# A change to a kernel

A Trainium2 kernel in Tile for eight cores. Each change is traced through the code before it is run; then its result is given, and at the end why.

## The inputs

From the reference program:

~~~python
D_MODEL = 1024
BATCH = 1
SEQ = 1024
DEPTH = 1
D_MIX = D_MODEL
SC_WIDTH = D_MIX // 4
SC_GROUPS = 4
SC_KERNEL = 3
GDN_WIDTH = D_MIX // 2
GDN_HEADS = 4
GDN_HEAD_DIM = GDN_WIDTH // GDN_HEADS
GDN_CONV = 4
GDN_CHUNK = 64
SB_WIDTH = D_MIX - SC_WIDTH - GDN_WIDTH
SB_HEADS = 4
SB_HEAD_DIM = SB_WIDTH // SB_HEADS
SB_BLOCK = 128
D_FF = 256 * ((8 * D_MODEL // 3 + 255) // 256)
FFN_CONV = 3
NORM_EPS = 1e-6
SPLIT_SIZES = (SC_WIDTH, SC_WIDTH, SC_WIDTH,
               GDN_WIDTH, GDN_WIDTH, GDN_WIDTH, GDN_WIDTH, GDN_HEADS, GDN_HEADS,
               SB_WIDTH, SB_WIDTH, SB_WIDTH)
D_IN_PROJ = 3 * SC_WIDTH + 4 * GDN_WIDTH + 2 * GDN_HEADS + 3 * SB_WIDTH
kernel_name = 'hymba_style_conv_gdn_stickbreaking_hybrid'
_drawn_inputs = setup_float32
def setup_float32(seed: int = 0) -> dict:
    key = jax.random.key(0)
    ks = jax.random.split(key, 16)
    f32 = jnp.float32
    nrm = lambda k, shape: jax.random.normal(k, shape, f32)
    dt = jnp.exp(jax.random.uniform(ks[6], (DEPTH, GDN_HEADS), f32, np.log(1e-3), np.log(1e-1)))
    return {
        'x': nrm(ks[0], (BATCH, SEQ, D_MODEL)),
        'w_norm_mix': 1.0 + 0.02 * nrm(ks[1], (DEPTH, D_MODEL)),
        'w_mix_in': nrm(ks[2], (DEPTH, D_MODEL, D_IN_PROJ)) * D_MODEL ** -0.5,
        'w_sconv': nrm(ks[3], (DEPTH, SC_KERNEL, SC_WIDTH)) * SC_KERNEL ** -0.5,
        'w_gdn_conv': nrm(ks[4], (DEPTH, GDN_CONV, 3 * GDN_WIDTH)) * GDN_CONV ** -0.5,
        'gdn_a_log': jnp.log(jax.random.uniform(ks[5], (DEPTH, GDN_HEADS), f32, 1.0, 16.0)),
        'gdn_dt_bias': dt + jnp.log(-jnp.expm1(-dt)),
        'w_gdn_norm': 1.0 + 0.02 * nrm(ks[7], (DEPTH, GDN_HEAD_DIM)),
        'w_mix_out': nrm(ks[8], (DEPTH, D_MIX, D_MODEL)) * D_MIX ** -0.5,
        'w_norm_ffn': 1.0 + 0.02 * nrm(ks[9], (DEPTH, D_MODEL)),
        'w_ffn_up': nrm(ks[10], (DEPTH, D_MODEL, 2 * D_FF)) * D_MODEL ** -0.5,
        'w_ffn_conv': nrm(ks[11], (DEPTH, FFN_CONV, 2 * D_FF)) * FFN_CONV ** -0.5,
        'w_ffn_down': nrm(ks[12], (DEPTH, D_FF, D_MODEL)) * D_FF ** -0.5,
        'w_norm_final': 1.0 + 0.02 * nrm(ks[13], (D_MODEL,)),
    }
def setup_float32(seed=0):
    import zlib
    import numpy as np
    out = dict(_drawn_inputs(seed))
    spreads = {}
    factors = {'w_gdn_norm': 7.349, 'w_norm_ffn': 4.347, 'w_norm_final': 2.742}
    for name, (base, spread) in spreads.items():
        noise = np.random.default_rng([zlib.crc32(name.encode()), seed]).standard_normal(out[name].shape)
        drawn = base * np.exp(spread * noise) if base else spread * noise
        out[name] = __import__('jax').numpy.asarray(drawn.astype(out[name].dtype))
    for name, factor in factors.items():
        out[name] = (out[name] * factor).astype(out[name].dtype)
    return out
def setup_inputs():
    return {k: jnp.asarray(v).astype(jnp.bfloat16) for k, v in setup_float32(0).items()}
~~~

## The kernel

This version passes the check below. Parts that the changes do not touch are left out, as marked.

~~~python
import contextlib
import numpy as np
import ml_dtypes
import concourse.bass as bass
from concourse import mybir
from concourse.libnrt import (
    PhysicalAddress,
    get_dma_mask_from_physical,
    logical_to_physical_core_id,
)
BF = mybir.dt.bfloat16
F32 = mybir.dt.float32
ACTF = mybir.ActivationFunctionType
ALU = mybir.AluOpType
PSUM = bass.MemoryType.PSUM
POOL = mybir.EngineType.Pool
RG = [list(range(8))]
EPS = 1e-6
NEG = -1e30
def input_shard_spec():
    return {"w_ffn_down": (None, None, "hbm")}
def _phys(arm, rank):
    lg = arm.logical - arm.logical % 8 + rank
    return logical_to_physical_core_id(lg, arm.node_id_4, trn_type="TRN2")
def _route(arm, src, dst):
    ps, pd = _phys(arm, src), _phys(arm, dst)
    return PhysicalAddress.from_phys(pd), get_dma_mask_from_physical(ps, pd)
# ... lines 28 to 56 left out
SYNC = mybir.DependencyClass.Sync
ORD = {mybir.EngineType.PE, mybir.EngineType.Activation, mybir.EngineType.DVE}
NOSYNC = mybir.DependencyClass.NoSync
def _tables():
    P = 128
# ... lines 62 to 67 left out
    def blk(n):
        return np.where(i[:, None] // n == i[None, :] // n, 1.0, 0.0)
# ... lines 70 to 76 left out
    core = np.zeros((8, P, 16))
# ... lines 78 to 86 left out
def kernel(tc, ins, outs):
    nc = tc.nc
    V, A, G, T, S = nc.vector, nc.scalar, nc.gpsimd, nc.tensor, nc.sync
# ... lines 90 to 110 left out
    def dep(later, earlier, cls):
        tc.add_manual_dep(
            later.ins, earlier.ins.name, mybir.DependencyInfo(cls, mybir.DependencyReason.DATA), reason="order"
        )
    with contextlib.ExitStack() as st:
        cp = st.enter_context(tc.tile_pool(name="cp", bufs=1))
        wk2 = st.enter_context(tc.tile_pool(name="wk2", bufs=2))
        cur_pool = [cp]
        def sb(shape, dt, name, pool=None):
            return (pool or cur_pool[0]).tile(shape, dt, name=name)
        chm = tc.tile_pool(name="ch", bufs=1)
        ch = chm.__enter__()
        cur_pool[0] = ch
        e1m = tc.tile_pool(name="e1", bufs=1)
        e1 = e1m.__enter__()
        KV = sb([128, 3, 512], BF, "KV", cp)
        MB = sb([128, 3, 512], BF, "MB", cp)
        YB = sb([128, 4, 128], BF, "YB", cp)
        HO = sb([128, 8, 132], BF, "HO", cp)
        hs = sb([128, 8, 132], BF, "hs", cp)
        HL = sb([128, 2, 16], BF, "HL", cp)
        sqz = sb([128, 512], BF, "sqz")
        rowsA = sb([128, 3, 256], BF, "rowsA", e1)
        rowsS = sb([128, 128], BF, "rowsS", e1)
        rowsB = sb([128, 1408], BF, "rowsB", e1)
        sx = sb([128, 4], F32, "sx")
        mhalf = sb([128, 8], F32, "mhalf", cp)
# ... lines 138 to 149 left out
        V.memset(MB5[:, :, :, 128:256], 0.0)
        V.memset(sqz[:], 0.0)
        tb = sb([128, 12 * 128], BF, "tb", cp)
        tf = sb([128, 256], F32, "tf")
        tcore = sb([128, 16], F32, "tcore")
        xt = [sb([128, 1024], BF, f"xt{b}", e1) for b in range(2)]
        xh = sb([128, 1024], BF, "xh", e1)
        wmix = sb([128, 1024], BF, "wmix", e1)
        idt = sb([128, 128], BF, "idt", cp)
        alog = sb([128, 2], BF, "alog", e1)
        ea = sb([128, 2], F32, "ea")
        A.dma_start(out=wmix[:], in_=ins["w_norm_mix"][0:1, :].partition_broadcast(128))
        A.dma_start(out=idt[:], in_=bf_d[:, 0:128])
        for b in range(2):
            S.dma_start(out=xt[b][:], in_=x_d[bass.ds(pair_row + b * 128, 128), :])
        S.dma_start(out=xh[0:3, :], in_=x_d[bass.ds(halo_row, 3), :])
        S.dma_start(out=alog[:], in_=ins["gdn_a_log"][0:1, bass.ds(s2, 2)].partition_broadcast(128))
        S.dma_start(out=tcore[:], in_=core_d[bass.ds(pid, 1)].rearrange("a p f -> (a p) f"))
        gcv = ins["w_gdn_conv"][0].rearrange("k (j c) -> k j c", j=3)
        S.dma_start(out=rowsA[0:4], in_=gcv[:, :, bass.ds(s256, 256)])
        def wload(name, start, width, dyn):
            t = sb([128, 8, width], BF, "w_" + name, e1)
            S.dma_start(out=t[:], in_=win[:, :, bass.ds(dyn + start, width)])
            return t
        wg = sb([128, 8, 2, 2], BF, "wg", e1)
        wgd = win[:, :, 2816:2824].rearrange("p k (y h) -> p k y h", y=2)
        for y in range(2):
            S.dma_start(out=wg[:, :, y, :], in_=wgd[:, :, y, bass.ds(s2, 2)])
        w_k = wload("k", 1280, 256, s256)
        dtb = sb([128, 2], BF, "dtb", e1)
        S.dma_start(out=dtb[:], in_=ins["gdn_dt_bias"][0:1, bass.ds(s2, 2)].partition_broadcast(128))
        S.dma_start(out=tb[:], in_=bf_d[:, :])
        S.dma_start(out=tf[:], in_=f32_d[:, :])
        S.dma_start(out=rowsS[0:3, :], in_=ins["w_sconv"][0][:, bass.ds(s128, 128)])
# ... lines 184 to 188 left out
        w_z = wload("z", 2304, 256, s256)
        w_sc = [wload(f"sc{j}", 256 * j, 128, s128) for j in range(3)]
        fc = ins["w_ffn_conv"][0]
        S.dma_start(out=rowsB[0:3, :], in_=fc[:, bass.ds(s1408, 1408)])
        S.dma_start(out=rowsB[3:6, :], in_=fc[:, bass.ds(s1408 + 2816, 1408)])
        wgn = sb([128, 128], BF, "wgn")
        S.dma_start(out=wgn[:], in_=ins["w_gdn_norm"][0:1, :].partition_broadcast(128))
        wgh = sb([128, 128], BF, "wgh")
        xo = sb([128, 1024], BF, "xo", cp)
        S.dma_start(out=xo[:], in_=x_d[bass.ds(own_row, 128), :])
# ... lines 199 to 201 left out
        def load_after(gate, out, in_):
            d = S.dma_start(out=out, in_=in_)
            dep(d, gate, SYNC)
# ... lines 205 to 207 left out
        def load_wo(gate):
            for i, r0 in enumerate(wo_row[0] + wo_row[1]):
                load_after(gate, wo[:, i, :], wod[bass.ds(r0, 128), :])
        def load_wup(gate, j):
            w = 256 if j < 5 else 128
            for gv in range(2):
                load_after(
                    gate, wup[j][:, :, gv, :], wup_d[:, :, bass.ds(s1408 + gv * 2816 + j * 256, w)]
                )
        tbl = [tb[:, 128 * i : 128 * i + 128] for i in range(12)]
        _, nident, mlater, nones, trin, mstrict, mupinc, mb8 = tbl[:8]
        ident = idt[:]
        mlv = tbl[8:12]
        onesf = tf[:, 0:128]
        utf = tf[:, 128:256]
        def bc4(ap, n=4):
            return ap.unsqueeze(1).broadcast_to([128, n, 128])
        V.tensor_copy(
            MB5[:, :, :, 0:128], ident.unsqueeze(1).unsqueeze(1).broadcast_to([128, 3, 2, 128])
        )
        def rstd(dst, ss, n, scale, eps=EPS, np_=128):
            tmp = wk2.tile([128, 8], F32, name="rtmp")
            V.tensor_scalar(tmp[0:np_, 0:n], ss, scale, eps, ALU.mult, ALU.add)
            G.tensor_tensor(dst, tmp[0:np_, 0:n], mhalf[0:np_, 0:n], ALU.pow)
        def rsq(dst, ss, add, n=1, np_=128):
            tmp = wk2.tile([128, 8], F32, name="rtmp")
            V.tensor_scalar(tmp[0:np_, 0:n], ss, add, None, ALU.add)
            G.tensor_tensor(dst, tmp[0:np_, 0:n], mhalf[0:np_, 0:n], ALU.pow)
        pmp = st.enter_context(tc.tile_pool(name="pm", bufs=1, space=PSUM))
        def ps(tag, dt=F32, n=512):
            bufs = {"pj": 2, "g": 4, "sb": 2}[tag]
            return pmp.tile([128, n], dt, name=tag, tag=tag, bufs=bufs)
        def halves(out, in_, first):
            e = (A.copy, V.tensor_copy) if first else (V.tensor_copy, A.copy)
            e[0](out[:, 0], in_[:, 0])
            e[1](out[:, 1], in_[:, 1])
        def warm(lhs, n, tag="pj"):
            o = ps(tag)
            for _ in range(n):
                T.matmul(o[:], lhsT=lhs, rhs=wz[:, 0:512], start=True, stop=True)
        hT = sb([128, 8, 260], BF, "hT", e1)
        scr = sb([128, 1024], BF, "scr", cp)
        xw = [sb([128, 1024], BF, f"xw{b}", e1) for b in range(2)] + [xh]
        dgr = [sb([128, 128], BF, f"dgr{b}", e1) for b in range(3)]
        rx = sb([128, 4], F32, "rx")
        order = tc.manual_schedule(engines=ORD)
        order.__enter__()
        warm(wz[:, 0:128], 16)
        warm(wz[:, bass.ds(t512, 128)], 1)
        A.activation(tiny[:, 4:5], tiny[:, 5:6], ACTF.Softplus)
        def spread(b, evs, tag):
            dst = hT[:, :, 4 + 128 * b : 132 + 128 * b]
            for n in range(2):
                tp = ps(tag)
                for k in range(4):
                    kk_ = 4 * n + k
                    T.matmul(
                        tp[:, k * 128 : (k + 1) * 128], lhsT=xw[b][:, kk_ * 128 : (kk_ + 1) * 128],
                        rhs=dgr[b][:], start=True, stop=True,
                    )
                evs[n](dst[:, 4 * n : 4 * n + 4, :], tp[:].rearrange("p (k t) -> p k t", k=4))
        A.activation(scr[:], xt[0][:], ACTF.Square, accum_out=sx[:, 0:1])
        V.tensor_tensor(xw[0][:], xt[0][:], wmix[:], ALU.mult)
        rsq(rx[:, 0:1], sx[:, 0:1], 1024 * EPS)
        A.activation(scr[:], xt[1][:], ACTF.Square, accum_out=sx[:, 1:2])
        V.tensor_tensor(xw[1][:], xt[1][:], wmix[:], ALU.mult)
        V.tensor_scalar(dgr[0][:], ident, rx[:, 0:1], 32.0, ALU.mult, ALU.mult)
        A.activation(scr[0:3, :], xh[0:3, :], ACTF.Square, accum_out=sx[0:3, 2:3])
        rsq(rx[:, 1:2], sx[:, 1:2], 1024 * EPS)
        V.tensor_scalar(dgr[1][:], ident, rx[:, 1:2], 32.0, ALU.mult, ALU.mult)
        rsq(rx[0:3, 2:3], sx[0:3, 2:3], 1024 * EPS, np_=3)
        spread(0, (V.tensor_copy, A.copy), "pj")
        V.tensor_tensor(xw[2][0:3, :], xh[0:3, :], wmix[0:3, :], ALU.mult)
        V.tensor_scalar(
            dgr[2][0:3, 0:3], ident[0:3, 0:3], rx[0:3, 2:3], tcore[0:3, 8:9], ALU.mult, ALU.mult
        )
        warm(wz[:, 0:128], 1, "sb")
        spread(1, (A.copy, V.tensor_copy), "g")
        warm(wz[:, 0:128], 5, "sb")
        G.tensor_tensor(ea[:], euler[:], alog[:], ALU.pow)
        tp = ps("g")
        tp3 = tp[:, 0:32].rearrange("p (k t) -> p k t", k=8)
        for k in range(8):
            T.matmul(
                tp3[:, k, 0:3], lhsT=xw[2][0:3, k * 128 : (k + 1) * 128], rhs=dgr[2][0:3, 0:3],
                start=True, stop=True,
            )
        V.tensor_copy(hT[:, :, 1:4], tp3[:, :, 0:3])
        cwg = sb([128, 3, 2, 4], F32, "cwg")
        tp = ps("g", BF, 1024)
        tp4 = tp[:, 0:24].rearrange("p (j h k) -> p j h k", j=3, h=2)
        for j in range(3):
            for h in range(2):
                T.transpose(tp4[:, j, h, :], rowsA[0:4, j, 128 * h : 128 * h + 128], ident[0:4, 0:4])
        V.tensor_copy(cwg[:], tp4)
        dg = sb([128, 3, 2, 4, 128], BF, "dg", e1)
        def proj(w, c0):
            pj = ps("pj")
            for k in range(8):
                T.matmul(
                    pj[:, 0:259], lhsT=w[:, k, c0 : c0 + 128], rhs=hT[:, k, 1:260],
                    start=(k == 0), stop=(k == 7),
                )
            return pj
        def proj_u(w, h):
            pj = proj(w, 128 * h)
            u = wk2.tile([128, 259], BF, name="u", bufs=4)
            A.copy(u[:], pj[:, 0:259])
            return u
        def conv(cps, j, h, u):
            for k in range(4):
                T.matmul(
                    cps[:, 256 * h : 256 * h + 256], lhsT=dg[:, j, h, k, :], rhs=u[:, k : k + 256],
                    start=(k == 0), stop=(k == 3),
                )
        def diag(e, j, h):
            for k in range(4):
                e.tensor_scalar(dg[:, j, h, k, :], ident, cwg[:, j, h, k : k + 1], None, ALU.mult)
        def sq4(name, bufs=None):
            return ch.tile([128, 4, 128], BF, name=name, bufs=bufs)
        def pair(t, g):
            return t[:, 2 * g : 2 * g + 2, :]
        s_v = sb([128, 4], F32, "s_v")
        s_w = sb([128, 4], F32, "s_w")
        nekd = sb([128, 4], F32, "nekd")
        du, dE = sq4("du"), sq4("dE")
        KVr = sb([128, 4, 256], BF, "KVr")
        nKd = sq4("nKd")
        PT, qe, zw, nET, Bs = (sq4(n) for n in ("PT", "qe", "zw", "nET", "Bs"))
        vT, qT = sq4("vT"), sq4("qT")
        zs = sb([128, 2, 256], BF, "zs")
        YT = sb([128, 2, 4, 128], BF, "YT", cp)
        WU = sb([128, 4, 256], BF, "WU")
        W = WU[:, :, 0:128]
        U = WU[:, :, 128:256]
        MM = sb([128, 2, 2, 128], BF, "MM")
        M0t = sb([128, 2, 128], BF, "M0t")
        mbm = sb([128, 512], BF, "mbm")
        cw = sb([128, 11, 8], F32, "cw", cp)
        c_q = sb([128, 4], F32, "c_q")
        c_q2 = sb([128, 4], F32, "c_q2")
        cws = sb([128, 4], F32, "cws")
        sp = sb([128, 8, 512], BF, "sp")
        KVk = KV[:].rearrange("p s (y b t) -> p s y b t", y=2, b=2)
        kvm = sb([128, 512], BF, "kvm")
        kT = sq4("kT")
        own = kvm[:].rearrange("p (y b t) -> p y b t", y=2, b=2)
        q1 = sqz[:].rearrange("p (h q) -> p h q", h=2)[:, :, 128:256]
        def i4(t):
            return t[:].rearrange("p (i t) -> p i t", i=4)
        def bcs(ap):
            return ap.unsqueeze(2).broadcast_to([128, 4, 128])
        def acc2(g, terms):
            o = ps("g", F32, 256)
            for c in range(2):
                i = 2 * g + c
                for n, (lhs, rhs) in enumerate(terms):
                    T.matmul(
                        o[:, 128 * c : 128 * c + 128],
                        lhsT=lhs[:, i, :] if lhs.shape[1] == 4 else lhs,
                        rhs=rhs[:, i, :] if rhs.shape[1] == 4 else rhs,
                        start=(n == 0), stop=(n == len(terms) - 1),
                    )
            return o[:].rearrange("p (i t) -> p i t", i=2)
        def ev(n, out, in_):
            (A.copy if n % 2 == 0 else V.tensor_copy)(out, in_)
        def chain():
            S2t, N2, N2t, F4, Yt = (sq4(n) for n in ("S2t", "N2", "N2t", "F4", "Yt"))
            Cl = [sq4(f"C{l}") for l in range(4)]
            X, Xt = sq4("X", 2), sq4("Xt", 2)
            for g in range(2):
                ev(g, pair(S2t, g), acc2(g, [(ident, ident), (N, ident)]))
            yield
            for g in range(2):
                ev(g, pair(N2, g), acc2(g, [(nident, N), (S2t, N)]))
                ev(g + 1, pair(N2t, g), acc2(g, [(N, nident), (N, S2t)]))
            V.tensor_tensor(Cl[0][:], L[:], bc4(mlv[0]), ALU.mult)
            yield
            for g in range(2):
                V.tensor_tensor(pair(F4, g), acc2(g, [(N2t, N2)]), bc4(ident, 2), ALU.add)
                ev(0, pair(Yt, g), acc2(g, [(ident, S2t), (N2, S2t)]))
            V.tensor_tensor(Cl[1][:], L[:], bc4(mlv[1]), ALU.mult)
            yield
            for g in range(2):
                ev(g + 1, pair(Xt, g), acc2(g, [(F4, Yt)]))
                ev(g, pair(X, g), acc2(g, [(Yt, F4)]))
            yield
            for l in range(4):
                Z = sq4("Z", 2)
                Xn = sq4("X", 2) if l < 3 else None
                Xtn = sq4("Xt", 2)
                for g in range(2):
                    ev(g, pair(Z, g), acc2(g, [(Cl[l], Xt)]))
                if l < 2:
                    V.tensor_tensor(Cl[l + 2][:], L[:], bc4(mlv[l + 2]), ALU.mult)
                yield
                for g in range(2):
                    V.tensor_tensor(pair(Xtn, g), pair(Xt, g), acc2(g, [(X, Z)]), ALU.add)
                    if l < 3:
                        ev(0, pair(Xn, g), acc2(g, [(ident, X), (Z, X)]))
                X, Xt = Xn, Xtn
                yield
            for a in range(2):
                pw = ps("g")
                for c in range(2):
                    i = 2 * a + c
                    T.matmul(pw[:, 256 * c : 256 * c + 256], lhsT=Xt[:, i, :], rhs=KVr[:, i, :], start=True, stop=True)
                ev(a, WU[:, 2 * a : 2 * a + 2, :], pw[:].rearrange("p (c t) -> p c t", c=2))
            yield
            for a in range(2):
                pm1 = ps("g", F32, 256)
                for h in range(2):
                    o, i = pm1[:, 128 * h : 128 * h + 128], 2 * h + a
                    w = (nKd[:, i, :], W[:, i, :])
                    T.matmul(o, lhsT=ident, rhs=dE[:, i, :], start=True, stop=False)
                    T.matmul(o, lhsT=w[a], rhs=w[1 - a], start=False, stop=True)
                ev(a, MM[:, a].rearrange("p h t -> p (h t)"), pm1[:])
            for a in range(2):
                pb = ps("g", F32, 256)
                for c in range(2):
                    T.matmul(
                        pb[:, 128 * c : 128 * c + 128], lhsT=nKd[:, 2 * a + c, :], rhs=U[:, 2 * a + c, :],
                        start=True, stop=True,
                    )
                ev(a, Bs[:, 2 * a : 2 * a + 2, :].rearrange("p i t -> p (i t)"), pb[:])
            yield
            for h in range(2):
                pc = ps("g", F32, 256)
                T.matmul(pc[:, 0:128], lhsT=MM[:, 0, h, :], rhs=MM[:, 1, h, :], start=True, stop=True)
                T.matmul(pc[:, 128:256], lhsT=ident, rhs=Bs[:, 2 * h + 1, :], start=True, stop=False)
                T.matmul(pc[:, 128:256], lhsT=MM[:, 1, h, :], rhs=Bs[:, 2 * h, :], start=False, stop=True)
                ev(h, mbm[:, 256 * h : 256 * h + 256], pc[:])
            _exchange(
                tc, "mb", [MB[:]],
                lambda me: [
                    (r, MB[:, me // 2, :], mbm[:]) for r in range(8) if r % 2 == me % 2 and r > me
                ],
                [MB[:]],
            )
            mb_gate = G.tensor_copy(tiny[0:1, 1:2], MB[0:1, 0, 0:1])
            for j in (1, 2):
                load_wup(mb_gate, j)
            load_after(mb_gate, wnf[:], ins["w_norm_ffn"][0:1, :].partition_broadcast(128))
        def hq(ap):
            return ap.rearrange("p (h q) -> p h q", h=2)
        def keys(u):
            return own[:, 0, 1 - u, :] if u < 2 else KVk[:, (7 - u) // 2, 0, (7 - u) % 2, :]
        def vals(u):
            return own[:, 1, 1 - u, :] if u < 2 else KVk[:, (7 - u) // 2, 1, (7 - u) % 2, :]
        def zmm(u, stop):
            z = ps("sb")
            if u < 2:
                full = hq(z[:, 0:256]) if u == 0 else z[:]
                diagonal = full if u == 0 else hq(z[:])[:, :, 0:128]
                T.matmul(full, lhsT=keys(u), rhs=q1 if u == 0 else sqz[:], start=True, stop=False)
                T.matmul(
                    diagonal, lhsT=ident, rhs=mlater.unsqueeze(1).broadcast_to([128, 2, 128]),
                    start=False, stop=stop,
                )
            else:
                T.matmul(z[:], lhsT=keys(u), rhs=sqz[:], start=True, stop=stop)
            return z
        def bias(u):
            return 0.0 if u < 2 else tcore[:, (7 - u) // 2 : (7 - u) // 2 + 1]
        def wid(u):
            return 256 if u == 0 else 512
        rs = [None] * 8
        av_box = []
        def sums(u):
            t = wk2.tile([128, 512], BF, name="rs", bufs=6)
            if u == 1:
                G.tensor_copy(hq(t[:])[:, :, 0:128], hq(sp[:, 1, :])[:, :, 0:128])
                G.tensor_tensor(
                    hq(t[:])[:, :, 128:256], hq(sp[:, 1, :])[:, :, 128:256], hq(sp[:, 0, 0:256]), ALU.add
                )
            else:
                G.tensor_tensor(t[:], rs[u][:], sp[:, u, :], ALU.add)
            rs[u + 1] = t
        def soft(u):
            z = zmm(u, True)
            A.activation(sp[:, u, 0 : wid(u)], z[:, 0 : wid(u)], ACTF.Softplus, bias=bias(u))
            if 1 <= u < 7:
                sums(u)
        def expo(u):
            z = zmm(u, False)
            T.matmul(z[:, 0 : wid(u)], lhsT=trin, rhs=sp[:, u, 0 : wid(u)], start=False, stop=(u == 0))
            if u == 1:
                T.matmul(hq(z[:])[:, :, 128:256], lhsT=nones, rhs=hq(sp[:, 0, 0:256]), start=False, stop=True)
            elif u > 1:
                T.matmul(z[:], lhsT=nones, rhs=rs[u][:], start=False, stop=True)
            at = wk2.tile([128, 512], BF, name="at", bufs=3)
            A.activation(at[:, 0 : wid(u)], z[:, 0 : wid(u)], ACTF.Exp, bias=bias(u))
            return at
        def avmm(u, at):
            if not av_box:
                av_box.append(ps("pj"))
            av = av_box[0]
            for h in range(2):
                n, c = (128, 128) if u == 0 else (256, 0)
                T.matmul(
                    av[64 * h : 64 * h + 64, c : 256], lhsT=vals(u)[:, 64 * h : 64 * h + 64],
                    rhs=at[:, n * h : n * h + n], start=(u == 1), stop=(u == 7), skip_group_check=True,
                )
        def silu2(out, x, t):
            A.activation(t, x, ACTF.Tanh, scale=0.5)
            return lambda: V.scalar_tensor_tensor(out, t, 1.0, x, ALU.add, ALU.mult)
        def filler():
            pv = ps("pj")
            for b in range(2):
                for k in range(8):
                    T.matmul(
                        pv[:, 128 * b : 128 * b + 128], lhsT=hT[:, k, 4 + 128 * b : 132 + 128 * b],
                        rhs=w_sv[:, k, :], start=(k == 0), stop=(k == 7),
                    )
            A.copy(kvm[:, 256:512], pv[:, 0:256])
            _exchange(
                tc, "kv", [KV[:]],
                lambda me: [
                    (r, KV[:, me // 2, :], kvm[:]) for r in range(8) if r % 2 == me % 2 and r > me
                ],
                [KV[:]],
            )
            G.tensor_tensor(du[:], dsym[:], bc4(mupinc), ALU.mult)
            kv_gate = G.tensor_copy(tiny[0:1, 0:1], KV[0:1, 0, 0:1])
            load_wo(kv_gate)
            load_wup(kv_gate, 0)
            yield
            pj = proj(w_sq, 0)
            A.mul(sqz[0:64, 0:256], pj[0:64, 3:259], 0.125)
            A.mul(sqz[64:128, 256:512], pj[64:128, 3:259], 0.125)
            yield
            u0 = proj_u(w_v, 0)
            soft(0)
            yield
            u1 = proj_u(w_v, 1)
            V.tensor_tensor(s_w[:], s_l[:], eG[:], ALU.mult)
            V.tensor_scalar(nekd[:], ekd[:], -1.0, None, ALU.mult)
            soft(1)
            yield
            ktp = ps("pj", BF)
            for i in range(4):
                T.transpose(ktp[:, 128 * i : 128 * i + 128], kT[:, i, :], ident)
            soft(2)
            soft(3)
            V.tensor_tensor(KVr[:, :, 0:128], i4(ktp), bcs(s_w[:]), ALU.mult)
            yield
            u2 = proj_u(w_q, 0)
            V.tensor_tensor(nKd[:], i4(ktp), bcs(nekd[:]), ALU.mult)
            for i in range(4):
                G.tensor_scalar(dE[:, i, :], ident, eGC[:, i : i + 1], None, ALU.mult)
            G.tensor_scalar(wgh[:], wgn[:], 0.5, None, ALU.mult)
            soft(4)
            yield
            u3 = proj_u(w_q, 1)
            soft(5)
            V.scalar_tensor_tensor(s_v[:], beta[:], 0.5, rk[:], ALU.mult, ALU.mult)
            yield
            cv = ps("pj")
            conv(cv, 2, 0, u0)
            soft(6)
            yield
            conv(cv, 2, 1, u1)
            soft(7)
            A.activation(tiny[:, 6:7], tiny[:, 5:6], ACTF.Tanh)
            yield
            pz = ps("pj")
            def zproj(b):
                for k in range(8):
                    T.matmul(
                        pz[:, 256 * b : 256 * b + 256], lhsT=hT[:, k, 4 + 128 * b : 132 + 128 * b],
                        rhs=w_z[:, k, :], start=(k == 0), stop=(k == 7),
                    )
            zproj(0)
            late = silu2(vT[:].rearrange("p i t -> p (i t)"), cv[:], scr[:].bitcast(F32))
            yield
            late()
            cq = ps("sb")
            conv(cq, 0, 0, u2)
            yield
            conv(cq, 0, 1, u3)
            vtp = ps("pj", BF)
            for i in range(4):
                T.transpose(vtp[:, 128 * i : 128 * i + 128], vT[:, i, :], ident)
            for i in range(4):
                A.mul(KVr[:, i, 128:256], vtp[:, 128 * i : 128 * i + 128], s_v[:, i : i + 1])
            yield
            late = silu2(qT[:].rearrange("p i t -> p (i t)"), cq[:], utg[:].rearrange("p i t -> p (i t)"))
            zproj(1)
            yield
            late()
            late = silu2(zs[:].rearrange("p b c -> p (b c)"), pz[:], scr[:].bitcast(F32))
            scb = sb([128, 256], BF, "scb", e1)
            pj = proj(w_sc[0], 0)
            A.copy(scb[:], pj[:, 3:259])
            yield
            kq = ps("pj")
            for i in range(4):
                T.matmul(kq[:, 128 * i : 128 * i + 128], lhsT=kT[:, i, :], rhs=qT[:, i, :], start=True, stop=True)
            late()
            yield
            V.tensor_tensor(sqk[:, 1], qT[:], qT[:], ALU.mult)
            V.tensor_tensor(PT[:], i4(kq), du[:], ALU.mult)
            V.tensor_tensor(qe[:], qT[:], eGb[:], ALU.mult)
            scc = sb([128, 259], BF, "scc", e1)
            pj = proj(w_sc[1], 0)
            A.copy(scc[:], pj[:, 0:259])
            yield
            ssq = ps("pj")
            for i in range(4):
                T.matmul(ssq[:, i : i + 1], lhsT=sqk[:, 1, i, :], rhs=nones[:, 0:1], start=True, stop=True)
            rstd(c_q[:], ssq[:, 0:4], 4, -1.0, 4.0 * EPS)
            pj = proj(w_sc[2], 0)
            sch = sb([128, 259], BF, "sch", e1)
            V.tensor_tensor(sch[:], pj[:, 0:259], scc[:], ALU.mult)
            yield
            at = {1: expo(1)}
            tp = ps("pj", BF, 1024)
            T.transpose(tp[:, 0:3], rowsS[0:3, :], ident[0:3, 0:3])
            V.tensor_copy(cws[:, 0:3], tp[:, 0:3])
            sco = sb([128, 256], F32, "sco", e1)
            V.tensor_scalar(sco[:], sch[:, 3:259], cws[:, 2:3], None, ALU.mult)
            yield
            at[0] = expo(0)
            for k in (1, 0):
                V.scalar_tensor_tensor(
                    sco[:], sch[:, 1 + k : 257 + k], cws[:, k : k + 1], sco[:], ALU.mult, ALU.add
                )
            V.tensor_tensor(
                YT[:, :, 0, :], sco[:].rearrange("p (b t) -> p b t", b=2),
                scb[:].rearrange("p (b t) -> p b t", b=2), ALU.mult,
            )
            yield
            prev = [1, 0]
            for u in range(2, 8):
                at[u] = expo(u)
                p = prev.pop(0)
                avmm(p, at[p])
                prev.append(u)
                if u == 2:
                    V.tensor_tensor(
                        zw[:], zs[:].rearrange("p b (h c) -> p (b h) c", h=2), bc4(wgh[:]), ALU.mult
                    )
                    tp = ps("pj", BF, 1024)
                    for j in range(11):
                        T.transpose(tp[:, j * 8 : j * 8 + 6], rowsB[0:6, j * 128 : (j + 1) * 128], ident[0:6, 0:6])
                    V.tensor_copy(cw[:, :, 0:6], tp[:, 0:88].rearrange("p (j c) -> p j c", c=8)[:, :, 0:6])
                yield
            for p in prev:
                avmm(p, at[p])
            yield
            V.tensor_copy(YT[:, :, 3, :], av_box[0][:, 0:256].rearrange("p (b t) -> p b t", b=2))
            yield
        for j in (2, 0):
            for h in range(2):
                diag(G, j, h)
        gp = ps("g")
        for b in range(2):
            for k in range(8):
                T.matmul(
                    gp[:, 4 * b : 4 * b + 4], lhsT=hT[:, k, 4 + 128 * b : 132 + 128 * b],
                    rhs=wg[:, k].rearrange("p y h -> p (y h)"), start=(k == 0), stop=(k == 7),
                )
        gpv = gp[:, 0:8].rearrange("p (b y h) -> p y h b", b=2, y=2)
        ga = sb([128, 2, 2], F32, "ga")
        gb = sb([128, 2, 2], F32, "gb")
        gsp = sb([128, 2, 2], F32, "gsp")
        gg = sb([128, 4], F32, "gg")
        utg = sb([128, 4, 128], F32, "utg", e1)
        V.tensor_tensor(ga[:], gpv[:, 0], dtb[:].unsqueeze(2).broadcast_to([128, 2, 2]), ALU.add)
        A.activation(gsp[:], ga[:], ACTF.Softplus)
        A.activation(gb[:], gpv[:, 1], ACTF.Tanh, scale=0.5)
        u0 = proj_u(w_k, 0)
        diag(V, 1, 0)
        V.scalar_tensor_tensor(
            gg[:].rearrange("p (h b) -> p h b", h=2), gsp[:], -1.0,
            ea[:].unsqueeze(2).broadcast_to([128, 2, 2]), ALU.mult, ALU.mult,
        )
        for i in range(4):
            V.tensor_scalar(utg[:, i, :], utf, gg[:, i : i + 1], None, ALU.mult)
        diag(V, 1, 1)
        u1 = proj_u(w_k, 1)
        gcp = ps("g")
        T.matmul(gcp[:, 0:4], lhsT=utf, rhs=gg[:], start=True, stop=True)
        gbc = ps("g")
        T.matmul(gbc[:], lhsT=onesf, rhs=utg[:].rearrange("p i t -> p (i t)"), start=True, stop=True)
        gc = sb([128, 4], F32, "gc")
        ngc = sb([128, 4], F32, "ngc")
        V.tensor_copy(gc[:], gcp[:, 0:4])
        V.tensor_scalar(ngc[:], gcp[:, 0:4], -1.0, None, ALU.mult)
        beta = sb([128, 4], F32, "beta")
        V.tensor_scalar(beta[:], gb[:].rearrange("p h b -> p (h b)"), 0.5, 0.5, ALU.mult, ALU.add)
        cps = ps("sb")
        conv(cps, 1, 0, u0)
        conv(cps, 1, 1, u1)
        gbc3 = gbc[:].rearrange("p (i t) -> p i t", i=4)
        dif = utg
        dsym = sb([128, 4, 128], BF, "dsym")
        dl = sb([128, 4, 128], BF, "dl")
        def decay(g):
            for i in (2 * g, 2 * g + 1):
                A.activation(dif[:, i, :], gbc3[:, i, :], ACTF.Abs, bias=ngc[:, i : i + 1])
            A.activation(pair(dsym, g), pair(dif, g), ACTF.Exp, scale=-1.0)
        decay(0)
        V.tensor_tensor(pair(dl, 0), pair(dsym, 0), bc4(mstrict, 2), ALU.mult)
        th = scr[:].bitcast(F32)
        A.activation(th, cps[:], ACTF.Tanh, scale=0.5)
        V.scalar_tensor_tensor(
            kT[:].rearrange("p i t -> p (i t)"), th, 1.0, cps[:], ALU.add, ALU.mult
        )
        pj = proj(w_sk, 0)
        decay(1)
        A.copy(kvm[:, 0:256], pj[:, 3:259])
        sqk = sb([128, 2, 4, 128], BF, "sqk")
        V.tensor_tensor(sqk[:, 0], kT[:], kT[:], ALU.mult)
        V.tensor_tensor(pair(dl, 1), pair(dsym, 1), bc4(mstrict, 2), ALU.mult)
        gcl = sb([128, 4], F32, "gcl")
        ekd = sb([128, 4], F32, "ekd")
        eG = sb([128, 4], F32, "eG")
        eGC = sb([128, 4], F32, "eGC")
        eGb = sq4("eGb")
        V.tensor_copy(gcl[:], gbc3[:, :, 127])
        V.tensor_tensor(ekd[:], gcl[:], gc[:], ALU.subtract)
        fill = filler()
        next(fill)
        A.activation(eGb[:], gbc3, ACTF.Exp)
        A.activation(ekd[:], ekd[:], ACTF.Exp)
        A.activation(eG[:], gc[:], ACTF.Exp)
        A.activation(eGC[:], gcl[:], ACTF.Exp)
        A.activation(tiny[:, 6:7], tiny[:, 5:6], ACTF.Softplus)
        ssp = ps("g")
        for i in range(4):
            T.matmul(ssp[:, i : i + 1], lhsT=sqk[:, 0, i, :], rhs=nones[:, 0:1], start=True, stop=True)
        kk = ps("pj")
        for i in range(4):
            T.matmul(kk[:, 128 * i : 128 * i + 128], lhsT=kT[:, i, :], rhs=kT[:, i, :], start=True, stop=True)
        ssk = sb([128, 4], F32, "ssk")
        V.tensor_scalar(ssk[:], ssp[:, 0:4], -1.0, 4.0 * EPS, ALU.mult, ALU.add)
        s_l = sb([128, 4], F32, "s_l")
        V.reciprocal(s_l[:], ssk[:])
        V.tensor_tensor(s_l[:], s_l[:], beta[:], ALU.mult)
        next(fill)
        rk = sb([128, 4], F32, "rk")
        G.tensor_tensor(rk[:], ssk[:], mhalf[:, 0:4], ALU.pow)
        L = sq4("L")
        N = sq4("N")
# ... lines 753 to 760 left out
        def rest(n):
            for _ in range(n):
                next(fill, None)
# ... lines 764 to 778 left out
        for j in (1, 2):
# ... lines 780 to 782 left out
            dst = S2s[:] if j == 1 else Sst[:, :, 0, :]
            V.tensor_tensor(dst, pss[:, 0:256].rearrange("p (h c) -> p h c", h=2), MB5[:, j, :, 128:256], ALU.add)
            cur = dst
            rest(1)
# ... lines 787 to 789 left out
        V.tensor_tensor(
            Sst[:, :, 1, :], pss[:, 0:256].rearrange("p (h c) -> p h c", h=2),
            Bs[:].rearrange("p (h b) c -> p h b c", h=2)[:, :, 0, :], ALU.add,
        )
        rest(1)
# ... lines 795 to 801 left out
        for i in range(4):
            A.activation(scr[:, 0:128], po[:, 128 * i : 128 * i + 128], ACTF.Square, accum_out=so[:, i : i + 1])
        yg = sq4("yg")
        V.tensor_tensor(
# ... lines 806 to 814 left out
        for b in range(2):
            tp = ps("g", F32, 256)
            for h in range(2):
                i, c = 2 * h + b, 2 * b + h
                V.tensor_scalar(dfo[:, i, :], ident, fo[:, i : i + 1], None, ALU.mult)
                T.matmul(tp[:, 128 * h : 128 * h + 128], lhsT=yg[:, c, :], rhs=dfo[:, i, :], start=True, stop=True)
            A.copy(YT[:, b, 1:3, :], tp[:].rearrange("p (h t) -> p h t", h=2))
        for _ in fill:
            pass
        e1m.__exit__(None, None, None)
        chm.__exit__(None, None, None)
        cur_pool[0] = st.enter_context(tc.tile_pool(name="late", bufs=1, reuse_waits="tile"))
# ... lines 827 to 840 left out
        pmos = [ps("pj" if n < 2 else "sb") for n in range(4)]
        for n in range(4):
            sl = slice(256 * n, 256 * n + 256)
            T.matmul(pmos[n][:, 0:256], lhsT=ident, rhs=xo[:, sl], start=True, stop=False)
            for a in range(4):
# ... lines 846 to 849 left out
        for n in range(4):
            sl = slice(256 * n, 256 * n + 256)
            for a in range(4):
                T.matmul(pmos[n][:, 0:256], lhsT=YB[:, a, :], rhs=wo[:, 4 + a, sl], start=False, stop=(a == 3))
            A.activation(scr[:, sl], pmos[n][:, 0:256], ACTF.Square, accum_out=r2[:, n : n + 1])
            if n == 1:
                V.tensor_scalar(r2[:, 4:5], r2[:, 0:1], r2[:, 1:2], 1024 * EPS, ALU.add, ALU.add)
            if n == 2:
                V.tensor_tensor(r2[:, 4:5], r2[:, 4:5], r2[:, 2:3], ALU.add)
            if n == 3:
                rsq(r2[:, 5:6], r2[:, 3:4], r2[:, 4:5])
# ... lines 861 to 882 left out
        def hplan(me):
            if me % 2 == 1:
                out = [(r, HL[:, c, :], hlf) for r, c in ((me + 1, 1), (me + 2, 0)) if r < 8]
                return out + [(me - 1, HOf, hsf)]
            return [(me, HL[:, 0, :], hlf), (me + 1, HL[:, 1, :], hlf), (me + 1, HOf, hsf)]
# ... lines 888 to 893 left out
        def up_own(t):
            j, gv = t // 2, t % 2
            pu = ps("g" if t % 8 < 4 else ("sb" if t % 8 < 6 and t < 16 else "pj"))
            for k in range(8):
                T.matmul(
                    pu[:, 132:260], lhsT=wup[j // 2][:, k, gv, 128 * (j % 2) : 128 * (j % 2) + 128],
                    rhs=hs[:, k, 2:130], start=(k == 0), stop=(k == 7),
                )
            ups.append(pu)
# ... lines 903 to 927 left out
        CH = ((0, 4), (4, 8), (8, 10), (10, 11))
        HD = [sb([128, b - a, 256], BF, f"HD{a}") for a, b in CH]
        HP = [sb([128, b - a, 256], BF, f"HP{a}") for a, b in CH]
        OB = [[sb([128, 8, 129], F32, f"OB{b}{q}") for q in range(2)] for b in range(2)]
        OF = [sb([128, 4, 2, 2, 256], BF, f"OF{b}") for b in range(2)]
# ... lines 933 to 939 left out
        for j in range(11):
            gv_sb = []
            for gv in range(2):
# ... lines 943 to 953 left out
                t0 = wk2.tile([128, 2, 128], F32, name=f"t0{gv}")
                A.mul(t0[:], v[:, :, 2:130], cw[:, j, c + 2 : c + 3])
                t1 = wk2.tile([128, 2, 128], F32, name=f"t1{gv}")
                V.scalar_tensor_tensor(t1[:], v[:, :, 1:129], cw[:, j, c + 1 : c + 2], t0[:], ALU.mult, ALU.add)
                t2 = wk2.tile([128, 2, 128], BF, name=f"t2{gv}")
                V.scalar_tensor_tensor(t2[:], v[:, :, 0:128], cw[:, j, c : c + 1], t1[:], ALU.mult, ALU.add)
                gv_sb.append(t2)
            sg = wk2.tile([128, 2, 128], BF, name="sg")
# ... lines 962 to 968 left out
        acc = [[ps("sb" if b == 0 else "pj") for q in range(2)] for b in range(2)]
        def down(b, q, js, src=0, stop=False):
            for j in js:
                ci = next(i for i, (a, c) in enumerate(CH) if a <= j < c)
                hd = (HD, HP)[src][ci]
                off = t128[b if src == 0 else 1 - b]
                T.matmul(
                    acc[b][q][:, 0:256],
                    lhsT=hd[:].rearrange("p j t -> p (j t)")[:, bass.ds(off + 256 * (j - CH[ci][0]), 128)],
                    rhs=wdn[:, 11 * src + j, 256 * q : 256 * q + 256],
                    start=(j == 0 and src == 0), stop=(stop and j == js[-1]),
                )
# ... lines 981 to 1002 left out
        OM = [[sb([128, 129], F32, f"OM{b}{q}") for q in range(2)] for b in range(2)]
        ss = [sb([128, 8], F32, f"ss{b}") for b in range(2)]
        def send(b, q):
            sl = slice(256 * q, 256 * q + 256)
            V.tensor_tensor(x3[b][:, sl], X2[b][:, sl], acc[b][q][:, 0:256], ALU.add)
            A.activation(scr[:, sl], x3[b][:, sl], ACTF.Square, accum_out=OM[b][q][:, 128:129])
            V.tensor_tensor(OM[b][q][:, 0:128].bitcast(BF), x3[b][:, sl], wnl[:, sl], ALU.mult)
            _exchange(
                tc, f"o{b}{q}", [OB[b][q][:]],
                lambda me: [(0, OB[b][q][:, me, :], OM[b][q][:])] if me else [],
                [OB[b][q][:]],
            )
        def finish(b, cuts):
            sm = sb([128, 4], F32, f"sm{b}")
            V.tensor_tensor(ss[b][:, 0:1], OM[b][0][:, 128:129], OM[b][1][:, 128:129], ALU.add)
            V.tensor_tensor(ss[b][:, 1:8], OB[b][0][:, 1:8, 128], OB[b][1][:, 1:8, 128], ALU.add)
            V.tensor_tensor(sm[:], ss[b][:, 0:8:2], ss[b][:, 1:8:2], ALU.add)
            A.activation(sm[:], sm[:], ACTF.Sqrt, scale=1.0 / 1024, bias=epst[:])
            V.reciprocal(sm[:], sm[:])
# ... lines 1022 to 1025 left out
            for q in range(2):
                A.mul(OF[b][:, 0, 0, q, :], OM[b][q][:, 0:128].bitcast(BF), sm[:, 0:1])
                A.mul(OF[b][:, 0, 1, q, :], OB[b][q][:, 1, 0:128].bitcast(BF), sm[:, 0:1])
            with tc.If(pid == 0):
                for p0, p1 in cuts:
# ... lines 1031 to 1042 left out
~~~

## The check

Each version is built for the chip and then run in the instruction-level simulator with its race detector on. The run must end, and the outputs must be finite and agree with the reference within bounds. A version can fail by a data race, a semaphore race, a deadlock, NaN or inf, wrong values, a read of memory that it has not written, or a refusal by the build. The simulator fills memory that was never written with NaN and refuses most reads of bytes that still belong to an earlier tile. Tile gives a tile its slot at its first write; tiles of one tag take their slots in the order in which the code first writes them, while other ready work may be reordered; a deadlock over slots is found when the kernel is built.

## Change 1, to the kernel above

~~~diff
--- before.py
+++ after.py
@@ -465,7 +465,12 @@
                     start=False, stop=stop,
                 )
             else:
-                T.matmul(z[:], lhsT=keys(u), rhs=sqz[:], start=True, stop=stop)
+                for h in range(2):
+                    rows = slice(64 * h, 64 * h + 64)
+                    T.matmul(
+                        z[:, 256 * h : 256 * h + 256], lhsT=keys(u)[rows], rhs=sqz[rows, 256 * h : 256 * h + 256],
+                        start=True, stop=stop, skip_group_check=True,
+                    )
             return z
         def bias(u):
             return 0.0 if u < 2 else tcore[:, (7 - u) // 2 : (7 - u) // 2 + 1]
~~~

### Trace

1. The diff has one hunk, in the `else` branch of `zmm`, reached for u = 2..7. One K=128 matmul over `z[:]` becomes two K=64 matmuls. h=0 takes `keys(u)[0:64]` and `sqz[0:64, 0:256]` into `z[:, 0:256]`. h=1 takes `keys(u)[64:128]` and `sqz[64:128, 256:512]` into `z[:, 256:512]`. Both carry `start=True, stop=stop, skip_group_check=True`. The PSUM tag stays "sb" (bufs 2, [128, 512] fp32). No semaphore or SBUF tile is added.

2. Is the arithmetic the same? `V.memset(sqz[:], 0.0)` and then `A.mul(sqz[0:64, 0:256], ...)` and `A.mul(sqz[64:128, 256:512], ...)` make `sqz` block-diagonal. The dropped products, rows 64..127 against columns 0:256 and rows 0..63 against columns 256:512, are zeros. So the two contractions intend the same z, and every byte read has a writer under its old name.

3. Are the operands legal? `keys(u)` for u ≥ 2 is `KVk[:, (7 - u) // 2, 0, (7 - u) % 2, :]`, a [128, 128] view; u=2 gives slot 2, b=1, and u=7 gives slot 0, b=0. Its row slices are [64, 128], starting at partition 0 or 64, the same as the rhs slice. N is 256 and M is 128. Nothing here breaks an operand rule.

4. Which bank do the two write? `z = ps("sb")` is 512 × 4 = 2048 bytes, exactly one bank. h=0 fills bytes 0..1023 and h=1 fills bytes 1024..2047, both on partitions 0..127. So both write all four quadrants of one bank, at disjoint columns.

5. Can they be in flight together? h=0 occupies array rows 0..63 and h=1 occupies rows 64..127, so they are different row tiles. The Trainium skill's TensorE page says matmuls in distinct row groups run concurrently, a few ns apart. Its PSUM page says different row tiles may not access one bank at the same time, that software must order them, and that two such writes raise a collision at 4 or more fp32 columns. Here each has 256 columns.

6. Does anything order h=0 before h=1? Nothing is printed between them: no `dep`, no other tile, no wait. Both are TensorE instructions under `tc.manual_schedule(engines=ORD)`, adjacent in the loop. Tile gives two TensorE instructions queue order only, which does not suffice across row tiles; the safe form is a separate PSUM tile per row tile, and here `z` is shared. In-order completion does not keep the streams apart while both write. First trip: `soft(2)`, where h=0 and h=1 are issued back to back. Middle trip: `soft(4)` does the same. Last: `soft(7)`, and later `expo(2)` to `expo(7)`. A bank conflict arises on every trip.

7. Do the written-bits survive? In `soft`, `stop` is True and nothing accumulates after, so h=1's `start=True` clears h=0's bits while its data stay; apart from step 5 the values would be right. In `expo`, `zmm(u, False)` leaves the groups open. For u=2, h=0 writes columns 0:256 and sets their bits; h=1's `start=True` clears the whole 2 KiB bank on all quadrants and sets only columns 256:512. Then `T.matmul(z[:, 0 : wid(u)], lhsT=trin, ...)` with `start=False` overwrites columns 0:256 and adds on 256:512. The first head's q·k score is lost. The `nones` matmul then adds on set bits.

8. Does that loss matter? The exponent of the first head lacks its score for u = 2..7. Queries early in the pair reach those keys with much of the stick left, so their weights change on cores whose `bias(u)` does not mask them. `skip_group_check=True` silences a check and changes no bits. How far the output moves against the bound cannot be formed here.

9. Other neighbours: u < 2 keeps its K=128 pair with one `start=True`. `avmm` uses different column halves with K=128, hence different quadrants and no second row tile. The ScalarE reads of `z` still follow both matmuls by the tile's dependency.

10. Weighing: two faults. The unordered row-tile writes into one bank are met first, at `soft(2)`, and recur at every u ≥ 2. The cleared bits come later, at `expo(2)`, and would give finite wrong values if neither the conflict nor the group check stopped the run. The forecast is a PSUM bank conflict between the two K=64 matmuls, with wrong values as the fallback.

Verdict before the run: it fails with a data race (chance of passing: 5 in 100).

### Result

The version failed with a data race.

~~~text
concourse.bass_interp.WorkerRaceCondition: Worker process crashed during simulation: 1 (exit code 1)
Worker 1 raised bass_rust.PsumBankConflict: PSUM bank conflict (core 0): PE WRITE(sb_1275) and the earlier PE WRITE(sb_1275) both use PSUM bank 3, partitions 0-31, and nothing orders them: the earlier instruction is PE instruction #390 and engine PE is only synchronized with PE instructions through #336. PSUM collision: two Tensor Engine matmuls from different row tiles (stationary operands at SBUF partitions 0 and 64, tiling mode 64x128) write the same PSUM bank quadrant (partitions 0-127 and 0-127) without ordering. The PE array runs different row tiles of one tiling mode concurrently; on tr [cut]
Prior Instruction I-1276 :  PE Matmult out=[dt.float32@sb_1275_set:[[512, 128], [1, 256]]] in=[dt.bfloat16@sqz_116_set:[[512, 64], [1, 256]], dt.bfloat16@KV_110_set+1152:[[1536, 64], [1, 128]]] start_tensor_calc=True stop_tensor_calc=True tile_size=(64, 128) tile_position=(0, 0) ldweights=False  layer=timed_kernel
Current Instruction I-1277 :  PE Matmult out=[dt.float32@sb_1275_set+256:[[512, 128], [1, 256]]] in=[dt.bfloat16@sqz_116_set+33024:[[512, 64], [1, 256]], dt.bfloat16@KV_110_set+99456:[[1536, 64], [1, 128]]] start_tensor_calc=True stop_tensor_calc=True tile_size=(64, 128) tile_position=(64, 0) ldweights=False  update:S[PE_88]+=2 layer=timed_kernel
Prior Instruction Traceback:
File "kernel.py", line 765, in kernel
next(fill, None)
File "kernel.py", line 555, in filler
soft(2)
File "kernel.py", line 492, in soft
z = zmm(u, True)
File "kernel.py", line 470, in zmm
T.matmul(
~~~

## Trying a fix

Steps 4 to 6 found this: `soft(2)` runs both matmuls into `sb_1275`, bank 3, with stationary rows at partitions 0 and 64. The current write is I-1277; the unordered earlier one is I-1276, PE #390. Step 7's second `start=True` would then spoil `expo`. One bank per head cures both.

~~~diff
--- before.py
+++ after.py
@@ -456,6 +456,8 @@
             return own[:, 1, 1 - u, :] if u < 2 else KVk[:, (7 - u) // 2, 1, (7 - u) % 2, :]
         def zmm(u, stop):
-            z = ps("sb")
+            parts = []
             if u < 2:
+                z = ps("sb")
+                parts.append(z[:, 0 : wid(u)])
                 full = hq(z[:, 0:256]) if u == 0 else z[:]
                 diagonal = full if u == 0 else hq(z[:])[:, :, 0:128]
@@ -468,13 +470,15 @@
                 for h in range(2):
                     rows = slice(64 * h, 64 * h + 64)
+                    z = ps("sb", F32, 256)
                     T.matmul(
-                        z[:, 256 * h : 256 * h + 256], lhsT=keys(u)[rows], rhs=sqz[rows, 256 * h : 256 * h + 256],
-                        start=True, stop=stop, skip_group_check=True,
+                        z[:], lhsT=keys(u)[rows], rhs=sqz[rows, 256 * h : 256 * h + 256],
+                        start=True, stop=stop,
                     )
-            return z
+                    parts.append(z[:])
+            return parts
         def bias(u):
             return 0.0 if u < 2 else tcore[:, (7 - u) // 2 : (7 - u) // 2 + 1]
         def wid(u):
-            return 256 if u == 0 else 512
+            return 512 if u == 1 else 256
         rs = [None] * 8
         av_box = []
@@ -490,17 +494,18 @@
             rs[u + 1] = t
         def soft(u):
-            z = zmm(u, True)
-            A.activation(sp[:, u, 0 : wid(u)], z[:, 0 : wid(u)], ACTF.Softplus, bias=bias(u))
+            for h, z in enumerate(zmm(u, True)):
+                A.activation(sp[:, u, 256 * h : 256 * h + wid(u)], z, ACTF.Softplus, bias=bias(u))
             if 1 <= u < 7:
                 sums(u)
         def expo(u):
-            z = zmm(u, False)
-            T.matmul(z[:, 0 : wid(u)], lhsT=trin, rhs=sp[:, u, 0 : wid(u)], start=False, stop=(u == 0))
-            if u == 1:
-                T.matmul(hq(z[:])[:, :, 128:256], lhsT=nones, rhs=hq(sp[:, 0, 0:256]), start=False, stop=True)
-            elif u > 1:
-                T.matmul(z[:], lhsT=nones, rhs=rs[u][:], start=False, stop=True)
             at = wk2.tile([128, 512], BF, name="at", bufs=3)
-            A.activation(at[:, 0 : wid(u)], z[:, 0 : wid(u)], ACTF.Exp, bias=bias(u))
+            for h, z in enumerate(zmm(u, False)):
+                cols = slice(256 * h, 256 * h + wid(u))
+                T.matmul(z, lhsT=trin, rhs=sp[:, u, cols], start=False, stop=(u == 0))
+                if u == 1:
+                    T.matmul(hq(z)[:, :, 128:256], lhsT=nones, rhs=hq(sp[:, 0, 0:256]), start=False, stop=True)
+                elif u > 1:
+                    T.matmul(z, lhsT=nones, rhs=rs[u][:, cols], start=False, stop=True)
+                A.activation(at[:, cols], z, ACTF.Exp, bias=bias(u))
             return at
         def avmm(u, at):
~~~

Each row tile now writes its own bank, and its `start=True` clears only that bank, so `trin` and `nones` add onto both heads' scores. PSUM stays at 2 + 4 + 2 = 8 banks. Each u from 2 on needs both "sb" slots; the previous scores' ScalarE reads come earlier in program order and free them. The new risk is a left-out line that holds an "sb" tile across `rest`, which would deadlock. Chance of passing: 83 in 100.

The patched version passed the check.

The run confirms that one bank per head ends the fault, and that no left-out line holds an "sb" tile so as to deadlock, which the forecast had guessed at; it was not run on a chip. The patch keeps both K=64 matmuls. It gives up having the whole scores of two u's in the "sb" slots at once, since each u from 2 on takes both.

## Why change 1 failed

Two TensorE writes from different row tiles of one tiling mode may not reach one bank × quadrant unordered, even at disjoint columns; the Trainium skill's page on PSUM leaves that order to software. Before the change `T.matmul(z[:], lhsT=keys(u), rhs=sqz[:], start=True, stop=stop)` used the whole array, so there was no second row tile.

The fault is one that a chip can meet: the page reports error 1004 measured for such pairs at 4 or more fp32 columns, and here there are 256 each. This kernel on a chip: not run.

The trace in hindsight. Step 5 decided it, with step 6 finding nothing between the two writes.

The second fault, in step 7, follows from the bit rules. No run tests it: the failing run stopped in `soft(2)`, before any `expo`, and the patched version lacks it, since each head has its own bank and its own `start=True`.

Step 8 leans on bias values from `core`, whose lines are partly left out, and says the size cannot be formed. Step 10's "finite wrong values" is thus a guess, not run.

To carry over. When two matmuls run in different row tiles of one tiling mode, as when one is split along K into row slices at different start partitions, check that they do not write one PSUM bank × quadrant without a wait or an explicit drain between them, even if their columns are disjoint. If they share a bank × quadrant and a later matmul accumulates there, check also which `start=True` clears the other half's bits.
